# A change to a kernel

A Trainium2 kernel in raw Bass. Each change is traced through the code before it is run; then its result is given, and at the end why.

## The inputs

From the reference program:

~~~python
D_MODEL = 1024
BATCH = 1
SEQ = 512
DEPTH = 2
DEC_BATCH = 1
DEC_SEQ = 32
PAST_LEN = 256
CHUNK = 64
Q_BLOCK = 128
EPS = 1e-6
H_A = 8
A_NOPE = 64
A_ROPE = 32
A_V = 64
Q_LORA = 384
KV_LORA = 256
ROPE_THETA = 10000.0
H_B = 8
D_B = 64
H_C = 8
D_C = 64
H_IDX = 8
D_IDX = 64
TOPK_MAX = 256
NUM_BUCKETS = 32
MAX_DISTANCE = 256
N_BRANCH = 3
MIX_W = 512
D_FF = 2816
IN_SPLITS = (Q_LORA, KV_LORA, A_ROPE,
             H_B * D_B, H_B * D_B, H_B * D_B,
             H_C * D_C, D_C, D_C, H_IDX * D_IDX, D_IDX, H_IDX,
             D_MODEL, D_MODEL, D_MODEL)
IN_OFFSETS = tuple(int(o) for o in np.cumsum(IN_SPLITS)[:-1])
N_IN = int(sum(IN_SPLITS))
kernel_name = 'hybrid_mla_stickbreak_dsa_stream'
_drawn_inputs = setup_inputs
def setup_inputs(seed: int = 0) -> dict:
    key = jax.random.key(seed)
    ks = jax.random.split(key, 24)
    def nrm(k, shape, scale):
        return jax.random.normal(k, shape, jnp.float32) * scale
    def gain(k, shape):
        return 1.0 + 0.02 * jax.random.normal(k, shape, jnp.float32)
    return {
        'x_prompt': nrm(ks[0], (BATCH, SEQ, D_MODEL), 1.0),
        'x_sample': nrm(ks[1], (DEC_BATCH, DEC_SEQ, D_MODEL), 1.0),
        'cache_mla_ckv': nrm(ks[2], (DEPTH, DEC_BATCH, PAST_LEN, KV_LORA), 1.0),
        'cache_mla_krope': nrm(ks[3], (DEPTH, DEC_BATCH, PAST_LEN, A_ROPE), 1.0),
        'cache_sb_k': nrm(ks[4], (DEPTH, DEC_BATCH, PAST_LEN, H_B, D_B), 1.0),
        'cache_sb_v': nrm(ks[5], (DEPTH, DEC_BATCH, PAST_LEN, H_B, D_B), 1.0),
        'cache_dsa_k': nrm(ks[6], (DEPTH, DEC_BATCH, PAST_LEN, D_C), 1.0),
        'cache_dsa_v': nrm(ks[7], (DEPTH, DEC_BATCH, PAST_LEN, D_C), 1.0),
        'cache_dsa_kidx': nrm(ks[8], (DEPTH, DEC_BATCH, PAST_LEN, D_IDX), 1.0),
        'rel_bias': nrm(ks[9], (NUM_BUCKETS, H_C), 0.3),
        'ffn_pre_gain': gain(ks[10], (DEPTH, 2, D_MODEL)),
        'w_ffn_up': nrm(ks[11], (DEPTH, 2, D_MODEL, 2 * D_FF), D_MODEL ** -0.5),
        'w_ffn_down': nrm(ks[12], (DEPTH, 2, D_FF, D_MODEL), D_FF ** -0.5),
        'ffn_post_gain': gain(ks[13], (DEPTH, 2, D_MODEL)),
        'mix_pre_gain': gain(ks[14], (DEPTH, D_MODEL)),
        'w_in': nrm(ks[15], (DEPTH, D_MODEL, N_IN), D_MODEL ** -0.5),
        'mla_q_norm': gain(ks[16], (DEPTH, Q_LORA)),
        'w_mla_uq': nrm(ks[17], (DEPTH, Q_LORA, H_A * (A_NOPE + A_ROPE)), Q_LORA ** -0.5),
        'mla_kv_norm': gain(ks[18], (DEPTH, KV_LORA)),
        'w_mla_ukv': nrm(ks[19], (DEPTH, KV_LORA, H_A * (A_NOPE + A_V)), KV_LORA ** -0.5),
        'w_branch': nrm(ks[20], (DEPTH, N_BRANCH, MIX_W, D_MODEL), MIX_W ** -0.5),
        'w_o': nrm(ks[21], (DEPTH, D_MODEL, D_MODEL), D_MODEL ** -0.5),
        'mix_post_gain': gain(ks[22], (DEPTH, D_MODEL)),
    }
def setup_inputs(seed=0):
    import zlib
    import numpy as np
    out = dict(_drawn_inputs(seed))
    spreads = {}
    factors = {'mla_q_norm': 6.367, 'mla_kv_norm': 2.973}
    for name, (base, spread) in spreads.items():
        noise = np.random.default_rng([zlib.crc32(name.encode()), seed]).standard_normal(out[name].shape)
        drawn = base * np.exp(spread * noise) if base else spread * noise
        out[name] = __import__('jax').numpy.asarray(drawn.astype(out[name].dtype))
    for name, factor in factors.items():
        out[name] = (out[name] * factor).astype(out[name].dtype)
    return out
~~~

## The kernel

This version passes the check below. Parts that the changes do not touch are left out, as marked.

~~~python
import math
from contextlib import ExitStack
import numpy as np
import concourse.bass as bass
from concourse import mybir
F32 = mybir.dt.float32
F32R = mybir.dt.float32r
BF16 = mybir.dt.bfloat16
ALU = mybir.AluOpType
ACT = mybir.ActivationFunctionType
AX_X = mybir.AxisListType.X
P = 128
DEPTH, D, D_FF = 2, 1024, 2816
SEQ, NEW, PAST = 512, 32, 256
TOK = SEQ + NEW
HALF = TOK // 2
NKEY = SEQ + PAST + NEW
KEY_NEW = SEQ + PAST
# ... lines 19 to 23 left out
KD, KF = D // P, D_FF // P
# ... lines 25 to 30 left out
SCALE_A = (64 + 32) ** -0.5
# ... lines 32 to 35 left out
SLOT = 2048
NSLOT = 4
CH_FFN = KF + 2 * KD
CH_MIX = 48
CH_LAYER = 2 * CH_FFN + CH_MIX
assert CH_LAYER % NSLOT == 0
CH_A, CH_M, CH_B = 0, CH_FFN, CH_FFN + CH_MIX
PC_FFN = 2 * KF + 2 * KD
N_IN = 27
PC_MIX = N_IN + 48 + 8
PC_A, PC_M, PC_B = 0, PC_FFN, PC_FFN + PC_MIX
PC_LAYER = 2 * PC_FFN + PC_MIX
PIECE = 1408
T_FFN = (2 * KF + KD) // 2
T_MIX = 26
T_LAYER = 2 * T_FFN + T_MIX
T_A, T_M, T_B = 0, T_FFN, T_FFN + T_MIX
NORMS = {"pre_a": (0, 0, 8), "post_a": (1, 8, 8), "mix": (2, 16, 8), "q": (3, 24, 3), "kv": (4, 27, 2),
         "mix_post": (5, 29, 8), "pre_b": (6, 37, 8), "post_b": (7, 45, 8)}
N_NORM, N_SQ = 8, 53
LAG = 5
QUARTER = TOK // 4
SPREAD = {n: i for i, n in enumerate(("pre_a", "post_a", "mix", "mix_post", "pre_b", "post_b"))}
STEPS = [(p, s) for p in range(4) for s in range(NBLK)] + [(4, 4)]
N_STEP = len(STEPS)
N_PAIR = 10
N_HP = 4
N_BP = N_HP * NBLK
N_BU = N_BP + 3
MASK_AT = [0, 128, 384, 768, 1280]
# ... lines 66 to 72 stand in the diff
    t += [f"kA{i}" for i in range(4)] + [f"vA{i}" for i in range(4)] + ["pad"]
    return t + [f"wo{n}" for n in range(KD)]
MERGES = [(b, n) for b in (1, 0, 2) for n in range(KD)]
N_MERGE = len(MERGES)
FILLS = [[(0, 16), (16, 32), (32, 40), (40, 48), (48, 60), (60, 72)], [(0, 24), (24, 48), (48, 60), (60, 72)]] * 4
FILL = [(n, a, b) for n, spans in enumerate(FILLS) for a, b in spans]
TILES = mixer_tiles()
assert len(TILES) == 2 * T_MIX
TILE = {name: i for i, name in enumerate(TILES)}
V_CHUNKS = 4
LATE_TILES = TILES[8:12] + TILES[14:27]
# ... lines 84 to 90 left out
IN_PIECES = ([(i // 2, (i % 2) * 1024, 1024) for i in range(6)] + [(3 + i, 0, 1024) for i in range(V_CHUNKS)]
# ... lines 92 to 94 left out
PIECE_OF = {t: i for i, t in enumerate(TILES[:6])} | {t: 10 + i for i, t in enumerate(LATE_TILES)} | {f"wo{n}": N_IN + 48 + n for n in range(KD)}
V_DONE = {f"V{i}": i + 1 for i in range(V_CHUNKS - 1)}
VA_KEYS = [(0, 1), (2, 3), (4, 5), (6,)]
def build(nc, d):
    with ExitStack() as ctx:
# ... lines 100 to 103 left out
        PS = ctx.enter_context(nc.psum_tensor("PS", [P, 8, 512], F32))
        xT = sb("xT", [P, KD, TOK])
        uT_at = nc.sbuf_base
        uT = sb("uT", [P, KD, TOK])
        uT_r = nc.alloc_sbuf_tensor_at("uT_r", [P, KD, TOK], F32R, offset=uT_at)
        ring_at = nc.sbuf_base
        ring = sb("ring", [P, NSLOT, SLOT])
        ring_r = nc.alloc_sbuf_tensor_at("ring_r", [P, NSLOT, SLOT], F32R, offset=ring_at)
# ... lines 112 to 115 left out
        rstd = sb("rstd", [P, TOK])
# ... lines 117 to 127 left out
        def region_r(name, at, *shape):
            return nc.alloc_sbuf_tensor_at(name, [P, *shape], F32R, offset=arena_at + 4 * at)
# ... lines 130 to 138 left out
        u_l = region_r("u_l", 2 * KF * TOK, KD, TOK)
        piece_h = region_r("piece_h", (ARENA - 2 * PIECE) // 8 * 8, 2, PIECE)
        piece_f = region_r("piece_f", 30336, 2, 1024)
        gate_s = sq
# ... lines 143 to 148 stand in the diff
        qC = region(4832, 4, TOK)
        qB = region(7008, 4, TOK)
        kB = region(9184, 4, NKEY)
        kr = region(12384, NKEY)
        msk = arena[:, 13536:13536 + 784].bitcast(BF16)
        ckv = region(14320, KKV, NKEY)
        qI = region(15920, 4, SEQ + P)
# ... lines 156 to 164 left out
        vw_f = region(22296, SEQ + P)
# ... lines 166 to 191 left out
        merged = xT
        S = {n: sem(n) for n in (
            "consts_in", "gain_in", "table_out", "table_in", "xnew", "hready", "sq_ready", "sq_used",
            "root", "inv", "spread_first", "spread", "rstd_in", "yscaled", "cache_in", "rows_out", "y_out", "idx_done", "idx_rel", "idx_acc",
            "sel_ready", "lat_ready", "rope_step", "qr_ready", "dve_step", "act_step", "sb_done", "sb_soft",
# ... lines 197 to 203 stand in the diff
        loaded = [sem(f"slot_loaded{i}") for i in range(NSLOT)]
        blk = ctx.enter_context(nc.Block())
        def alone(eng):
            eng.nop(nofuse=True)
        def unit(u):
            return PS[:, 2 * u:2 * u + 2, :]
        def g_of(l, c):
            return gain[:, l, c:c + 1]
# ... lines 212 to 224 left out
        def turn_of(name):
            return T_M + TILE[name] // 2
# ... lines 227 to 234 left out
        def copy_probs(eng, copy, l, c, q):
# ... lines 236 to 238 left out
            tiles = key_tiles(STEPS[q][1])
# ... lines 240 to 245 left out
        def _(sp):
# ... lines 247 to 263 left out
            def ffn(l, ab, t0, c0, after):
                w0 = ab * KF
                with sp.Fori(0, 4) as i:
                    for j in range(4):
                        consumed(l, 1, t0 + i * 4 + j)
                        load(one("w_up", l, w0 + i * 4 + j + 4), 2048, c0 + j)
                for f in range(16, KF - 4):
                    consumed(l, 1, t0 + f)
                    load(one("w_up", l, w0 + f + 4), 2048, c0 + f)
                for f in range(KF - 4, KF):
                    consumed(l, 1, t0 + f)
                    load(one("w_dn", l, ab * 16 + f - KF + 4), 1408, c0 + f)
                with sp.Fori(0, 3) as i:
                    for j in range(4):
                        if j % 2 == 0:
                            consumed(l, j // 2, t0 + KF + i)
                        load(one("w_dn", l, ab * 16 + i * 4 + j + 4), 1408, c0 + KF + j)
                for j in range(4):
                    if after:
                        if j % 2 == 0:
                            consumed(l, j // 2, t0 + KF + 3)
                        after(j, c0 + KF + 12 + j)
# ... lines 286 to 317 left out
        def _(pool):
# ... lines 319 to 322 left out
            def low(l, p0, i, ch, at, n, buf=piece_m):
                pool.wait_ge(S["w_high"], l * PC_LAYER + p0 + i + 1)
                hi, w = buf[:, ch[1], 0:n].bitcast(F32), ring[:, ch[0] % NSLOT, at:at + n]
                nc.gpsimd.tensor_tensor(ring_r[:, ch[0] % NSLOT, at:at + n], w, hi, ALU.subtract).then_inc(S["w_low"], 1)
            def ffn(l, p0, c0):
                for j in range(8):
                    low(l, p0, j, (c0 + j // 2, j % 2), (j % 2) * 1024, 1024, piece_f if j < 2 else piece_h)
                with pool.Fori(0, 4) as i:
                    for j in range(8):
                        low(l, p0, i * 8 + 8 + j, (c0 + j // 2, j % 2), (j % 2) * 1024, 1024, piece_h)
                for j in range(40, 2 * KF):
                    low(l, p0, j, (c0 + j // 2, j % 2), (j % 2) * 1024, 1024, piece_h)
                for j in range(2 * KD):
                    low(l, p0, 2 * KF + j, (c0 + KF + j, j % 2), 0, PIECE, piece_h)
            for l in range(DEPTH):
                ffn(l, PC_A, CH_A)
                if l == 0:
                    pool.wait_ge(S["tab_sb"], 1)
                    pool.dma_start(d["t5"], topw_tab[0:H, :].unsqueeze(1).broadcast_to([H, P, NREL])).then_inc(S["table_out"], 16)
# ... lines 342 to 349 stand in the diff
                pool.wait_ge(S["xnew"], l * 24 + 16)
                alone(pool)
# ... lines 352 to 360 stand in the diff
                    dst = dst.rearrange("l p a b -> p (l a) b" if len(src.shape) == 3 else "l p a b -> p (l a b)")
                    pool.dma_start(dst, src).then_inc(S[out], 16)
# ... lines 363 to 373 stand in the diff
                row("s_kc", kC[0:DH, KEY_NEW:NKEY])
                row("p_vb", VB[:, 0:4, :])
                row("s_vb", VB[0:NEW, 6, :])
                row("p_vc", VC[:, 0:4, :])
                row("s_vc", VC[0:NEW, 6, :])
# ... lines 379 to 381 left out
                pool.dma_start(d["o_kr"][bass.ds(l, 1)].rearrange("l p b -> p (l b)")[:, 0:SEQ], kr[0:ROPE, 0:SEQ]).then_inc(S["rows_out"], 16)
                pool.dma_start(d["o_kr"][bass.ds(l, 1)].rearrange("l p b -> p (l b)")[:, SEQ:TOK], kr[0:ROPE, KEY_NEW:NKEY]).then_inc(S["rows_out"], 16)
# ... lines 384 to 391 left out
                def split(b, o, n):
                    for k in range(4):
                        alone(pool)
                        nc.gpsimd.tensor_copy(o_h[b][:, k, :], o[:, k, :]).then_inc(S["split"], 1)
                    for k in range(4):
                        pool.wait_ge(S["split"], l * 16 + n + k + 1)
                        nc.gpsimd.tensor_tensor(o_l[b][:, k, :], o[:, k, :], o_h[b][:, k, :].bitcast(F32), ALU.subtract).then_inc(S["split"], 1)
# ... lines 399 to 439 left out
        def _(pe):
            mm = nc.tensor.matmul
# ... lines 442 to 444 left out
            pe.sem_inc(S["root"], 1)
# ... lines 446 to 474 left out
            def spread(l, norm):
                pe.wait_ge(S["inv"], l * N_NORM + NORMS[norm][0] + 1)
                n = l * len(SPREAD) + SPREAD[norm]
                for half in range(2):
                    for bank in (6, 7):
                        j = 2 * (bank - 6) + half
                        ins = mm(PS[:, bank, QUARTER * half:QUARTER * half + QUARTER], ones[32 * j:32 * j + 1, :],
                                 root_q[32 * j:32 * j + 1, :], start=half == 0, stop=True, skip_group_check=True)
                        if half == 0:
                            ins.then_inc(S["spread_first"], 1)
                    if half == 0:
                        pe.wait_ge(S["spread_first"], 2 * n + 2)
                        alone(pe)
                ins.then_inc(S["spread"], 1)
            def square_sum(l, norm, k):
                j, q0, K = NORMS[norm]
                if k == 0 and norm != "kv":
                    pe.wait_ge(S["root"], l * N_NORM + j + 1)
                pe.wait_ge(S["sq_ready"], l * N_SQ + q0 + k + 1)
                if norm == "kv" and k == 0:
                    pe.wait_ge(S["idx_rel"], l * 32 + 34)
                if norm in SPREAD:
                    sum_quarters(sq[:, k % 2, :], k == 0, k == K - 1).then_inc(S["sq_used"], 1)
                    return
                for b in range(2):
                    ins = mm(PS[:, (6 if norm == "kv" else 4) + b, 0:HALF], ones, sq[:, (k + (norm == "kv")) % 2, HALF * b:HALF * b + HALF],
                             start=k == 0, stop=k == K - 1)
                ins.then_inc(S["sq_used"], 1)
# ... lines 503 to 510 left out
            def split_product(l, u, piece, hs, w_l, x_h, x_l, first=True, last=True, buf=piece_m):
                K = len(x_h)
                pe.wait_ge(S["w_high"], piece + 1)
                for k in range(K):
                    w = buf[:, hs, k * P:(k + 1) * P]
                    for n, x in enumerate((x_h, x_l)):
                        for b in range(2):
                            mm(PS[:, 2 * u + b, 0:HALF], w, x[k][:, HALF * b:HALF * b + HALF],
                               start=first and k == 0 and n == 0, stop=False)
                pe.wait_ge(S["w_low"], piece + 1)
                for k in range(K):
                    for b in range(2):
# ... lines 523 to 529 stand in the diff
                            before(k)
                        pe.wait_ge(S[ready[0]], ready[1] + k + 1)
                        for g in range(2):
                            if k == 0:
# ... lines 534 to 540 stand in the diff
                        spread(l, spread_at_end)
                    if k >= LAG:
                        q = k - LAG
                        for g in range(2):
# ... lines 545 to 551 stand in the diff
            def ffn(l, t0, c0, p0, pre, post, h0):
                u_h, u_lo = [uT_r[:, k, 0:TOK] for k in range(KD)], [u_l[:, k, :] for k in range(KD)]
                def up(f, ch):
                    for g in range(2):
                        open_tile(l, g, t0 + f)
                        split_product(l, g, l * PC_LAYER + p0 + f * 2 + g, g, ring_r[:, ch % NSLOT, g * 1024:g * 1024 + 1024],
                                      u_h, u_lo, buf=piece_h)
# ... lines 559 to 567 left out
                pe.wait_ge(vacated[1], l * T_LAYER + t0 + 11 + 2)
                def down(u, turn, n, ch):
                    open_tile(l, u, turn)
                    for kh in range(2):
                        if kh and u == 0:
                            pe.wait_ge(vacated[1], l * T_LAYER + t0 + KF + 2)
                        split_product(l, u, l * PC_LAYER + p0 + 2 * KF + n * 2 + kh, kh, ring_r[:, (ch + kh) % NSLOT, :],
                                      [act_h[:, 11 * kh + k, :] for k in range(11)], [act_l[:, 11 * kh + k, :] for k in range(11)],
                                      first=kh == 0, last=kh == 1, buf=piece_h)
                alone(pe)
                with pe.Fori(0, 2) as i:
                    for j in range(4):
# ... lines 580 to 588 stand in the diff
                    t = TILE[name]
                    open_tile(l, t % 2, T_M + t // 2)
                    product(t % 2, steps, **kw)
                def split_tile(name, x_h, x_l, chunk_of, at):
                    t, piece = TILE[name], PIECE_OF[name]
                    open_tile(l, t % 2, T_M + t // 2)
                    split_product(l, t % 2, l * PC_LAYER + PC_M + piece, (piece if piece < N_IN else piece - N_IN) % 2, ring_r[:, (ch + chunk_of) % NSLOT, at:at + 1024],
# ... lines 596 to 605 stand in the diff
                banks = [2 * (TILE[f"v{s // 2}"] % 2) + s % 2 for s in range(4)] + [4]
                pe.wait_ge(S["hready"], l * 24 + 16)
                for n in range(2):
                    open_tile(l, TILE[f"v{n}"] % 2, turn_of(f"v{n}"))
                for i in range(4):
                    piece = 6 + i
                    slot, at, _ = IN_PIECES[piece]
                    w_h, w_l = piece_m[:, piece % 2, :], ring_r[:, (ch + slot) % NSLOT, at:at + 1024]
                    pe.wait_ge(S["w_high"], l * PC_LAYER + PC_M + piece + 1)
# ... lines 615 to 619 left out
                    pe.wait_ge(S["w_low"], l * PC_LAYER + PC_M + piece + 1)
                    for s in range(5):
                        for kk in range(2):
                            k, n = 2 * i + kk, slice(512 * kk, 512 * kk + 512)
                            ins = mm(PS[:, banks[s], :], tokens(uT_r, k, s), w_l[:, n], start=False, stop=k == KD - 1)
                        if i == 3 and s == 1:
                            ins.then_inc(done[TILE["v0"] % 2], 1)
                    ins.then_inc(S["v_step"] if i < 3 else done[TILE["v1"] % 2], 1)
                    if i == 0:
                        pe.wait_ge(vacated[TILE["vw"] % 2], l * T_LAYER + turn_of("vw") + 3)
                        alone(pe)
                        for s in range(5):
# ... lines 632 to 637 stand in the diff
                    pe.wait_ge(S["idx_rel"], l * 32 + 2 * p + 2)
                    for e in range(2):
                        mm(PS[:, 6 + e, 0:w], qI[64 * e:64 * e + 64, h // 2, P * s:P * s + P], kI[64 * e:64 * e + 64, k0:k0 + w],
                           start=True, stop=True).then_inc(S["idx_done"], 1)
# ... lines 642 to 650 left out
                for name in ("v0", "v1", "kB2", "kB3"):
                    pe.wait_ge(vacated[TILE[name] % 2], l * T_LAYER + turn_of(name) + 3)
# ... lines 653 to 702 left out
            def tile_span(l, name, x_h, x_l, at, a, e):
                t, piece = TILE[name], l * PC_LAYER + PC_M + PIECE_OF[name]
                u, hs = t % 2, PIECE_OF[name] % 2
                w_l = ring_r[:, (CH_M + at[0]) % NSLOT, at[1]:at[1] + 1024]
# ... lines 707 to 722 left out
            def merge_span(l, m, u, a, e):
                b = MERGES[m][0]
                piece = l * PC_LAYER + PC_M + N_IN + 2 * m
                w_l = ring_r[:, (CH_M + 20 + m) % NSLOT, :]
                for i in range(a, e):
                    gate = i < 48
                    j, K = (i, KD) if gate else (i - 48, 4)
                    x_h, x_l = (uT_r, u_lm) if gate else (o_h[b], o_l[b])
# ... lines 731 to 836 left out
            def attend(l, c):
# ... lines 838 to 890 left out
                def values(q):
# ... lines 892 to 898 left out
                    tiles = key_tiles(s)
                    for hp in range(1 if s < 4 else 4):
                        for t, (_, m, at, vt) in enumerate(tiles):
                            for e in range(2):
                                h = 2 * p + e if s < 4 else 2 * hp + e
                                hv = DH * h if c == 0 else 0
                                if s < 4:
                                    cols, pt = slice(P * s, P * s + P), probT[n % 2][0:m, e, at:at + P]
                                else:
                                    i = at + NEW * (h % 4)
                                    cols, pt = slice(NEW * hp, NEW * hp + NEW), probT[n % 2][0:m, h // 4, i:i + NEW]
# ... lines 910 to 937 left out
        def _(act):
# ... lines 939 to 942 left out
            def square(l, norm, k, src, scale=1.0):
                act.wait_ge(S["sq_used"], l * N_SQ + NORMS[norm][1] + k + 1)
                b = (k + (norm == "kv")) % 2
                A(sq[:, b, :] if len(src.shape) == 2 else sq[:, b, :].rearrange("p (a b) -> p a b", a=2),
                  src, ACT.Square, scale=scale).then_inc(S["sq_ready"], 1)
            def root(l, norm, dst=rstd[:], bank=4):
                j, q0, K = NORMS[norm]
                act.wait_ge(S["sq_used"], l * N_SQ + q0 + K + 2)
                if norm in SPREAD:
                    A(root_q, PS[:, 4, 0:QUARTER], ACT.Sqrt, scale=1.0 / (K * P), bias=eps_c[:]).then_inc(S["root"], 1)
# ... lines 953 to 969 stand in the diff
            def first_high(l, c0):
                high(c0, 0, 0, 0, 1024, l, piece_f)
                high(c0, 0, 1, 1024, 1024, l, piece_f)
            def ffn(l, t0, c0, pre, post, v, following):
# ... lines 974 to 979 left out
                for k in range(KD):
                    act.wait_ge(S["xnew"], l * 24 + v * 8 + k + 1)
                    A(uT_r[:, k, 0:TOK], xT[:, k, :], ACT.Copy, scale=g_of(l, c + k)).then_inc(S["u_high"], 1)
# ... lines 983 to 1021 left out
                for n in range(KD):
# ... lines 1023 to 1025 left out
                    if n < KD - 1:
                        act.wait_ge(S["half_read"], q * KD + n + 1)
# ... lines 1028 to 1031 left out
                    square(l, post, n, unit(u)[:, :, 0:HALF])
                    A(y_f[:, n, :].rearrange("p (a b) -> p a b", a=2), unit(u)[:, :, 0:HALF], ACT.Copy).then_inc(vacated[u], 1)
                root(l, post)
            def mixer(l):
# ... lines 1036 to 1056 stand in the diff
                    u = unit_of(name) if at_hand else evac(name)
                    A(dst[:, 0:HALF], PS[:, 2 * u, 0:HALF], ACT.Copy)
                    A(dst[:, HALF:SEQ], PS[:, 2 * u + 1, 0:SEQ - HALF], ACT.Copy)
                    A(dst[:, KEY_NEW:NKEY], PS[:, 2 * u + 1, SEQ - HALF:HALF], ACT.Copy).then_inc(vacated[u], 1)
# ... lines 1061 to 1074 stand in the diff
                        to = dst[DH * e:DH * e + DH]
                        A(to[:, 0:HALF], PS[r:r + DH, 2 * u, 0:HALF], ACT.Copy)
# ... lines 1077 to 1085 stand in the diff
                vw = PS[:, 5, :].rearrange("p (s n) -> p s n", s=4)
                A(VC[:, 0:4, :], vw[:, :, 0:DH], ACT.Copy)
                A(wI[:, 0:4, :], vw[:, :, 96:96 + H], ACT.Copy)
                A(VC[:, 6, :], PS[:, 6, 0:DH], ACT.Copy)
                A(wI[:, 4, :], PS[:, 6, 96:96 + H], ACT.Copy)
                for i in range(1, 3):
                    act.wait_ge(S["v_step"], l * 3 + i + 1)
                    high_in(8 + i)
                for n in range(2):
# ... lines 1095 to 1098 left out
                    A(VB[:, 2 * n:2 * n + 2, :], unit(u), ACT.Copy).then_inc(vacated[u], 1)
# ... lines 1100 to 1209 left out
            def attend(l, c):
                dst = (qAn, qC)[c]
                def softmax(q):
# ... lines 1213 to 1217 left out
                    for e in range(2):
                        ins = A(x[:, e, 0:w], PS[:, e, 0:w] if c == 0 else x[:, e, 0:w], ACT.Exp,
                                scale=SCALE_A if c == 0 else 1.0, bias=nbias[:, b, e:e + 1], accum_out=sums[:, b, e:e + 1])
# ... lines 1221 to 1262 left out
        def _(dve):
# ... lines 1264 to 1274 left out
            halves = lambda v: v.rearrange("p (a b) -> p a b", a=2)
            def invert(l, norm, r=rstd[:]):
# ... lines 1277 to 1279 left out
                dve.wait_ge(S["inv"], l * N_NORM + j + 1)
            def rstd_of(l, norm):
                invert(l, norm, root_q)
                dve.wait_ge(S["spread"], l * len(SPREAD) + SPREAD[norm] + 1)
            def pre_norm(l, norm, v, u_f, u_lo):
                rstd_of(l, norm)
                c0 = NORMS[norm][1]
                def rest(k):
                    dve.wait_ge(S["u_high"], (l * 3 + v) * KD + k + 1)
                    V.tensor_tensor(u_lo[:, k, 0:TOK], u_f[:, k, 0:TOK], uT_r[:, k, 0:TOK].bitcast(F32), ALU.subtract).then_inc(S["hready"], 1)
                for k in range(KD):
                    V.scalar_tensor_tensor(out=halves(u_f[:, k, 0:TOK]), in0=halves(xT[:, k, :]), scalar=g_of(l, c0 + k),
                                           in1=unit(3)[:, :, 0:HALF], op0=ALU.mult, op1=ALU.mult).then_inc(S["u_norm"], 1)
                    if k:
                        rest(k - 1)
                rest(KD - 1)
            def split_input(l, pre, n_y, k):
# ... lines 1297 to 1302 stand in the diff
                    dve.wait_ge(S["sq_ready"], l * N_SQ + c0 + k + 1)
                    if k:
                        dve.wait_ge(S["sq_used"], l * N_SQ + c0 + k + 2)
                    ins = V.tensor_tensor(rstd[:], rstd[:], sq[:, k % 2, :], ALU.add) if k else V.tensor_copy(rstd[:], sq[:, 0, :])
                    ins.then_inc(S["sq_used"], 1)
                rstd_of(l, norm)
                def scale(k):
                    V.scalar_tensor_tensor(out=halves(y[:, k, :]), in0=halves(y[:, k, :]), scalar=g_of(l, c0 + k),
                                           in1=unit(3)[:, :, 0:HALF], op0=ALU.mult, op1=ALU.mult).then_inc(S["yscaled"], 1)
                def add(k):
# ... lines 1313 to 1315 left out
                    V.scalar_tensor_tensor(out=xT[:, k, :], in0=y[:, k, :], scalar=0.5 if half else 1.0, in1=xT[:, k, :],
                                           op0=ALU.mult, op1=ALU.add).then_inc(S["xnew"], 1)
# ... lines 1318 to 1335 left out
            def ffn(l, t0, pre, post, n_y, then):
                q = l * 2 + n_y // 2
                invert(l, pre, root_q)
                dve.wait_ge(S["rstd_in"], q + 1)
                def gated(f, j):
                    g, up = gate_s[:, j, :], unit(1)[:, :, 0:HALF]
                    filled(l, 0, t0 + f)
                    dve.wait_ge(vacated[1], l * T_LAYER + t0 + f + 1)
                    V.tensor_tensor(halves(g), unit(0)[:, :, 0:HALF], halves(rstd[:]), ALU.mult).then_inc(vacated[0], 1)
                    dve.wait_ge(S["silu_done"], q * KF + f + 1)
                    V.tensor_tensor(g, g, rstd[:], ALU.mult).then_inc(S["gate_step"], 1)
                    hi = act_h[:, bass.ds(f, 1)].rearrange("p o n -> p (o n)")
                    lo = act_l[:, bass.ds(f, 1)].rearrange("p o n -> p (o n)")
                    filled(l, 1, t0 + f)
                    dve.wait_ge(S["gate_step"], q * 3 * KF + f * 3 + 1)
                    V.tensor_tensor(halves(hi), halves(g), up, ALU.mult).then_inc(S["gate_step"], 1)
                    V.tensor_tensor(halves(g), halves(g), up, ALU.mult).then_inc(S["gate_step"], 1)
                    dve.wait_ge(S["gate_step"], q * 3 * KF + f * 3 + 3)
                    V.tensor_tensor(lo, g, hi.bitcast(F32), ALU.subtract).then_inc(vacated[1], 1)
                alone(dve)
                with dve.Fori(0, KF // 2) as i:
                    gated(i * 2, 0)
                    gated(i * 2 + 1, 1)
# ... lines 1359 to 1366 stand in the diff
                    a = acc[:, ACC_AT[s]:ACC_AT[s] + w]
                    for h in range(H):
                        dve.wait_ge(S["idx_rel"], l * 32 + i + 3)
                        if h == 0:
                            V.tensor_scalar(a, rel[:, i % 2, 0:w], wI[:, s, h:h + 1], None, ALU.mult).then_inc(S["idx_acc"], 1)
# ... lines 1372 to 1413 left out
                V.tensor_copy(o_h[2][:], qC).then_inc(S["split_c"], 1)
                dve.wait_ge(S["split_c"], l * 2 + 1)
                V.tensor_tensor(o_l[2][:], qC, o_h[2][:].bitcast(F32), ALU.subtract).then_inc(S["split_c"], 1)
# ... lines 1417 to 1419 left out
            def merge(l, m):
                halves = lambda v: v.rearrange("p (a b) -> p a b", a=2)
# ... lines 1422 to 1474 left out
            def branch_b(l):
# ... lines 1476 to 1480 left out
                for u in range(N_BU):
# ... lines 1482 to 1487 left out
                    if u < N_BP and u % 4 in (1, 2):
                        before = sb_s[:, :, 0:256] if u % 4 == 1 else sb_s[:, :, 896:1280]
# ... lines 1490 to 1497 left out
            def attend(l, c):
# ... lines 1499 to 1502 left out
                def bias(q):
# ... lines 1504 to 1528 left out
                    V.tensor_scalar(nbias[:, b, :], mx[:, b, :], -SCALE_A if c == 0 else -1.0, None, ALU.mult).then_inc(S["bias_ready"], 1)
# ... lines 1530 to 1541 left out
            for k in range(KD):
                dve.wait_ge(x_in[k], 16)
                alone(dve)
                dve.sem_inc(S["xnew"], 1)
# ... lines 1546 to 1552 stand in the diff
DVE_STEPS = (1 + 1 + 2 + sum(2 * (k // 8) - 1 + 7 for k in (TOPK, TOPK, TOPK, TOPK_S)) + 1
             + N_STEP * (1 + 2))
def t5_buckets():
# ... lines 1556 to 1582 left out
def kernel(**inputs):
# ... lines 1584 to 1587 left out
    onehot, cst, ropes = shape_constants()
    at = np.concatenate([[0], np.cumsum([384, 256, 32, 512, 512, 512, 512, 64, 64, 512, 64, 8, 1024, 1024, 1024])])
    part = {n: np.arange(at[i], at[i + 1]) for i, n in enumerate(
# ... lines 1591 to 1597 stand in the diff
    def tiles(w, n):
        k = w.shape[1]
        return w.reshape(L, k, P, n, P).transpose(0, 3, 2, 1, 4).reshape(L, n, P, k * P)
# ... lines 1601 to 1666 left out
    return tuple(np.ascontiguousarray(v) for v in (
        y[None, :SEQ], y[None, SEQ:], *group("p", slice(0, SEQ)), *group("s", slice(SEQ, TOK))))
~~~

## The check

Each version is built for the chip and then run in the instruction-level simulator with its race detector on. The run must end, and the outputs must be finite and agree with the reference within bounds. A version can fail by a data race, a semaphore race, a deadlock, NaN or inf, wrong values, a read of memory that it has not written, or a refusal by the build. The simulator fills memory that was never written with NaN and refuses most reads of bytes that still belong to an earlier tile. The race detector takes semaphore waits and drains, with what follows from them, as order. Queue order serves between TensorE's matmuls and transposes, except in the row-tile case below; on another engine it does not order a compute instruction's write after an earlier compute instruction's read, whatever the distance. It also counts as data races, when nothing orders them, two engines on one PSUM bank and 32-partition quadrant, reads included; two matmuls from different row tiles of one tiling mode into one bank and quadrant; and two Pool instructions in which different Q7 cores both read or both write the same 16 partitions, the cores being counted from each operand's start partition. A wait on an engine's compute instruction covers its earlier compute instructions. Most reads of SBUF or PSUM bytes last written under another tensor's name are refused, padding included.

## Change 1, to the kernel above

~~~diff
--- before.py
+++ after.py
@@ -66,7 +66,7 @@
 MASK_W = [128, 256, 384, 512, W_S]
 ACC_AT = {1: 1024, 2: 1280, 4: 1664, 3: 2176}
 def mixer_tiles():
-    t = ["qI0", "qI1", "kk", "qI2", "qI3", "vw", "v0", "v1"]
+    t = ["qI0", "qI1", "qI2", "qI3", "kk", "vw", "v0", "v1"]
     t += [f"qC{i}" for i in range(4)] + ["kr", "krs"] + [f"ql{i}" for i in range(KQ)] + [f"kv{i}" for i in range(KKV)]
     t += [f"qB{i}" for i in range(4)] + [f"kB{i}" for i in range(4)]
     t += [f"uq{i}" for i in range(4)] + ["qr0", "qs0", "qr1", "qs1"]
@@ -143,6 +143,8 @@
         piece_m = region_r("piece_m", ARENA - 2048, 2, 1024)
         u_norm_m = region(23448, KD, TOK)
         u_lm = region_r("u_lm", 23448, KD, TOK)
+        raw_h = region_r("raw_h", 4832, KD, TOK)
+        raw_l = region_r("raw_l", 9184, KD, TOK)
         VB = region(0, 7, 512)
         VC = region(3584, 7, DH)
         kC = region(4032, NKEY)
@@ -197,7 +199,8 @@
             "sb_sp_ready", "sb_cum", "sb_later", "sb_a_ready", "sb_pv", "sb_out", "s_done", "s_read", "bias_ready", "probs_ready",
             "pt_done", "pt_copied", "pv_done", "rinv_ready", "norm_ready", "branch_out", "t5_in01", "t5_in2", "t5_in3", "t5s_in",
             "merge_ready", "merge_step", "gate_done", "gate_out", "br_done", "br_out", "x_saved", "x_back", "init_ready", "tab_ps", "tab_sb", "u_norm", "u_high",
-            "w_high", "w_low", "half_read", "gate_step", "v_step", "split", "split_c", "vw_turned", "rows_ki", "silu_done", "ropes_in", "masks_ready")}
+            "w_high", "w_low", "half_read", "gate_step", "v_step", "split", "split_c", "vw_turned", "rows_ki", "silu_done", "ropes_in", "masks_ready",
+            "raw_high", "raw_low", "rstd_mix", "qi_scaled")}
         done = [sem("tile_done0"), sem("tile_done1")]
         vacated = [sem("tile_vacated0"), sem("tile_vacated1")]
         x_in = [sem(f"x_in{k}") for k in range(KD)]
@@ -342,8 +345,8 @@
                 def lows(a, b):
                     for i in range(a, b):
                         ch, at, n = IN_PIECES[i]
-                        low(l, PC_M, i, (CH_M + ch, i % 2), at, n, piece_f if i < 2 else piece_m)
-                lows(0, 2)
+                        low(l, PC_M, i, (CH_M + ch, i % 2), at, n, piece_f if i in (0, 1, 4, 5) else piece_m)
+                lows(0, 4)
                 def cached(dst, name):
                     pool.dma_start(dst, d[name][bass.ds(l, 1)].rearrange(
                         "l p a b -> p (l a) b" if len(dst.shape) == 3 else "l p a b -> p (l a b)")).then_inc(S["cache_in"], 16)
@@ -352,9 +355,7 @@
                 cached(kI[:, SEQ:KEY_NEW], "c_kidx")
                 cached(kC[:, SEQ:KEY_NEW], "c_dsk")
                 cached(VC[:, 4:6, :], "c_dsv")
-                cached(kB[:, :, SEQ:KEY_NEW], "c_sbk")
                 cached(VB[:, 4:6, :], "c_sbv")
-                cached(kr[:, SEQ:KEY_NEW], "c_kr")
                 cached(ckv[:, :, SEQ:KEY_NEW], "c_ckv")
                 def row(name, src, out="rows_out"):
                     dst = d[name][bass.ds(l, 1)]
@@ -363,11 +364,16 @@
                 def evacuated(name):
                     pool.wait_ge(vacated[TILE[name] % 2], l * T_LAYER + turn_of(name) + 3)
                     alone(pool)
-                lows(2, 5)
+                lows(4, 5)
+                pool.wait_ge(done[1], l * T_LAYER + turn_of("qI3") + 1)
+                alone(pool)
+                cached(kB[:, :, SEQ:KEY_NEW], "c_sbk")
+                cached(kr[:, SEQ:KEY_NEW], "c_kr")
+                lows(5, 7)
                 evacuated("kk")
                 row("p_ki", kI[0:DH, 0:SEQ], "rows_ki")
                 row("s_ki", kI[0:DH, KEY_NEW:NKEY], "rows_ki")
-                lows(5, 12)
+                lows(7, 12)
                 evacuated("v0")
                 evacuated("v1")
                 row("p_kc", kC[0:DH, 0:SEQ])
@@ -523,7 +529,48 @@
                         ins = mm(PS[:, 2 * u + b, 0:HALF], w_l[:, k * P:(k + 1) * P], x_h[k][:, HALF * b:HALF * b + HALF],
                                  start=False, stop=last and k == K - 1)
                 ins.then_inc(done[u] if last else S["half_read"], 1)
-            def first_pair(l, piece, w_l, x_h, x_l, ready, buf, before=None, spread_at_end=None):
+            def opening(l, piece, high, low, x_h, x_l, ready_h, ready_l, norm, early):
+                tiles = [(0, (0, 1)), (1, (0, 1))] + [(2, (1,))] * early
+                def part(g, b, w, x, k, start, stop):
+                    return mm(PS[:, 2 * g + b, 0:HALF], w[:, k * P:k * P + P], x[k][:, HALF * b:HALF * b + HALF], start=start, stop=stop)
+                for k in range(KD + LAG):
+                    if k < KD:
+                        pe.wait_ge(S[ready_h[0]], ready_h[1] + k + 1)
+                        for g, spans in tiles:
+                            if k == 0:
+                                pe.wait_ge(S["w_high"], piece + g + 1)
+                            for b in spans:
+                                part(g, b, high[g], x_h, k, k == 0, False)
+                        square_sum(l, norm, k)
+                        pe.wait_ge(S[ready_l[0]], ready_l[1] + k + 1)
+                        for g, spans in tiles:
+                            for b in spans:
+                                part(g, b, high[g], x_l, k, False, False)
+                    if k == KD + LAG - 2:
+                        pe.wait_ge(S["tab_sb"], 1)
+                        spread(l, norm)
+                    if k >= LAG:
+                        q = k - LAG
+                        for g, spans in tiles:
+                            if q == 0:
+                                pe.wait_ge(S["w_low"], piece + g + 1)
+                            for b in spans:
+                                ins = part(g, b, low[g], x_h, q, False, q == KD - 1)
+                            if q == KD - 1 and g < 2:
+                                ins.then_inc(done[g], 1)
+                rest = (0,) if early else (0, 1)
+                pe.wait_ge(S["root"], l * N_NORM + NORMS[norm][0] + 2)
+                pe.wait_ge(S["w_high"], piece + 3)
+                for k in range(KD):
+                    for n, x in enumerate((x_h, x_l)):
+                        for b in rest:
+                            part(2, b, high[2], x, k, k == 0 and n == 0, False)
+                pe.wait_ge(S["w_low"], piece + 3)
+                for k in range(KD):
+                    for b in rest:
+                        ins = part(2, b, low[2], x_h, k, False, k == KD - 1)
+                ins.then_inc(done[0], 1)
+            def first_pair(l, piece, w_l, x_h, x_l, ready, buf, before=None, spread_at_end=None, units=(0, 1)):
                 for k in range(KD + LAG):
                     if k < KD:
                         if before:
@@ -534,7 +581,7 @@
                                 pe.wait_ge(S["w_high"], piece + g + 1)
                             for n, x in enumerate((x_h, x_l)):
                                 for b in range(2):
-                                    mm(PS[:, 2 * g + b, 0:HALF], buf[:, g, k * P:(k + 1) * P], x[k][:, HALF * b:HALF * b + HALF],
+                                    mm(PS[:, 2 * units[g] + b, 0:HALF], buf[:, g, k * P:(k + 1) * P], x[k][:, HALF * b:HALF * b + HALF],
                                        start=k == 0 and n == 0, stop=False)
                     if k == KD + LAG - 2 and spread_at_end:
                         pe.wait_ge(S["tab_sb"], 1)
@@ -545,7 +592,7 @@
                             if q == 0:
                                 pe.wait_ge(S["w_low"], piece + g + 1)
                             for b in range(2):
-                                ins = mm(PS[:, 2 * g + b, 0:HALF], w_l[g][:, q * P:(q + 1) * P], x_h[q][:, HALF * b:HALF * b + HALF],
+                                ins = mm(PS[:, 2 * units[g] + b, 0:HALF], w_l[g][:, q * P:(q + 1) * P], x_h[q][:, HALF * b:HALF * b + HALF],
                                          start=False, stop=q == KD - 1)
                             if q == KD - 1:
                                 ins.then_inc(done[g], 1)
@@ -580,9 +627,6 @@
                         down(j % 2, t0 + KF + j // 2 + i * 2, i * 4 + j, c0 + KF + 2 * j)
                 sum_partitions(l, post)
             def mixer(l):
-                for k in range(KD):
-                    square_sum(l, "mix", k)
-                spread(l, "mix")
                 ch = CH_M
                 u_h, u_lo = [uT_r[:, k, :] for k in range(KD)], [u_lm[:, k, :] for k in range(KD)]
                 def tile(name, steps, **kw):
@@ -596,10 +640,15 @@
                                   x_h, x_l)
                 for g in range(2):
                     open_tile(l, g, T_M)
-                first_pair(l, l * PC_LAYER + PC_M, [ring_r[:, ch % NSLOT, g * 1024:g * 1024 + 1024] for g in range(2)], u_h, u_lo, ("hready", l * 24 + 8),
-                           piece_f)
-                for i in range(2, 6):
-                    split_tile(TILES[i], u_h, u_lo, IN_PIECES[i][0], IN_PIECES[i][1])
+                r_h, r_l = [raw_h[:, k, :] for k in range(KD)], [raw_l[:, k, :] for k in range(KD)]
+                opening(l, l * PC_LAYER + PC_M, (piece_f[:, 0, :], piece_f[:, 1, :], piece_m[:, 0, :]),
+                        (ring_r[:, ch % NSLOT, 0:1024], ring_r[:, ch % NSLOT, 1024:2048], ring_r[:, (ch + 1) % NSLOT, 0:1024]),
+                        r_h, r_l, ("raw_high", l * KD), ("raw_low", l * KD), "mix", True)
+                split_tile("qI3", r_h, r_l, IN_PIECES[3][0], IN_PIECES[3][1])
+                for name in ("qI0", "qI2"):
+                    pe.wait_ge(vacated[0], l * T_LAYER + turn_of(name) + 3)
+                first_pair(l, l * PC_LAYER + PC_M + 4, [ring_r[:, (ch + 2) % NSLOT, g * 1024:g * 1024 + 1024] for g in range(2)], u_h, u_lo,
+                           ("hready", l * 24 + 8), piece_f, units=(0, 2))
                 def tokens(x, k, s):
                     at = P * s if s < 4 else TOK - P
                     return x[:, k, at:at + P]
@@ -632,6 +681,7 @@
                             ins = nc.tensor.transpose(PS[:, 5 + s // 4, P * (s % 4):P * (s % 4) + P], vw_f[:, P * s:P * s + P], ident)
                         ins.then_inc(S["vw_turned"], 1)
                 pe.wait_ge(S["cache_in"], (l * N_CACHE + N_CACHE) * 16)
+                pe.wait_ge(S["qi_scaled"], l * 5 + 5)
                 for p in range(16):
                     s, h = 1 + p // 4, 2 * (p % 4)
                     k0, w = keys(s)
@@ -953,17 +1003,8 @@
                     return
                 A(dst.rearrange("p (a b) -> p a b", a=2), PS[:, bank:bank + 2, 0:HALF], ACT.Sqrt, scale=1.0 / (K * P),
                   bias=eps_c[:]).then_inc(S["root"], 1)
-            def pre_norm(l, norm, v):
-                for k in range(KD):
-                    act.wait_ge(S["xnew"], l * 24 + v * 8 + k + 1)
-                    square(l, norm, k, xT[:, k, :])
-                root(l, norm)
             def filled(l, u, turn):
                 act.wait_ge(done[u], l * T_LAYER + turn + 1)
-            def high_input(l, u):
-                for k in range(KD):
-                    act.wait_ge(S["u_norm"], l * KD + k + 1)
-                    A(uT_r[:, k, :], u[:, k, :], ACT.Copy).then_inc(S["u_high"], 1)
             def high(ch, i, hs, at, n, l, buf=piece_m):
                 act.wait_ge(loaded[ch % NSLOT], (l * (CH_LAYER // NSLOT) + ch // NSLOT + i + 1) * 16)
                 A(buf[:, hs, 0:n], ring[:, ch % NSLOT, at:at + n], ACT.Copy).then_inc(S["w_high"], 1)
@@ -1036,21 +1077,27 @@
                 def high_in(i):
                     if i < N_IN:
                         ch, at, n = IN_PIECES[i]
-                        high(CH_M + ch, 0, i % 2, at, n, l)
+                        high(CH_M + ch, 0, i % 2, at, n, l, piece_f if i in (4, 5) else piece_m)
                     elif N_IN + 48 <= i < N_IN + 48 + KD:
                         ch, at, n = OUT_PIECES[i - N_IN - 48]
                         high(CH_M + ch, 0, (i - N_IN) % 2, at, n, l)
                 high_in(2)
                 high_in(3)
-                pre_norm(l, "mix", 1)
-                high_input(l, u_norm_m)
+                for k in range(KD):
+                    act.wait_ge(S["xnew"], l * 24 + 8 + k + 1)
+                    A(raw_h[:, k, :], xT[:, k, :], ACT.Copy, scale=g_of(l, NORMS["mix"][1] + k)).then_inc(S["raw_high"], 1)
+                    square(l, "mix", k, xT[:, k, :])
+                root(l, "mix")
+                def high_input(k):
+                    act.wait_ge(S["u_norm"], l * KD + k + 1)
+                    A(uT_r[:, k, :], u_norm_m[:, k, :], ACT.Copy).then_inc(S["u_high"], 1)
                 def unit_of(name):
                     return TILE[name] % 2
                 def evac(name):
                     t = TILE[name]
                     u = t % 2
                     filled(l, u, T_M + t // 2)
-                    if name in PIECE_OF and PIECE_OF[name] > 1:
+                    if name in PIECE_OF and PIECE_OF[name] > 3:
                         high_in(PIECE_OF[name] + 2)
                     return u
                 def to_keys(name, dst, at_hand=False):
@@ -1061,14 +1108,24 @@
                 def to_queries(name, dst, scale=1.0, at_hand=False):
                     u = unit_of(name) if at_hand else evac(name)
                     A(dst.rearrange("p (a b) -> p a b", a=2), unit(u)[:, :, 0:HALF], ACT.Copy, scale=scale).then_inc(vacated[u], 1)
-                def to_blocks(name, dst):
-                    u = evac(name)
+                def to_blocks(name, dst, u):
+                    e = evac(name)
                     A(dst[:, 0:HALF], PS[:, 2 * u, 0:HALF], ACT.Copy)
                     A(dst[:, HALF:SEQ], PS[:, 2 * u + 1, 0:SEQ - HALF], ACT.Copy)
                     A(dst[:, SEQ:SEQ + P].rearrange("p (a b) -> p a b", a=4),
-                      PS[:, 2 * u + 1, SEQ - HALF:HALF].unsqueeze(1).broadcast_to([P, 4, NEW]), ACT.Copy).then_inc(vacated[u], 1)
-                to_blocks("qI0", qI[:, 0, :])
-                to_blocks("qI1", qI[:, 1, :])
+                      PS[:, 2 * u + 1, SEQ - HALF:HALF].unsqueeze(1).broadcast_to([P, 4, NEW]), ACT.Copy).then_inc(vacated[e], 1)
+                high_input(0)
+                to_blocks("qI1", qI[:, 1, :], 1)
+                high_input(1)
+                to_blocks("qI0", qI[:, 0, :], 0)
+                high_in(4)
+                high_input(2)
+                high_in(5)
+                high_input(3)
+                to_blocks("qI2", qI[:, 2, :], 2)
+                for k in range(4, KD):
+                    high_input(k)
+                to_blocks("qI3", qI[:, 3, :], 1)
                 u = evac("kk")
                 for r, dst in ((0, kI), (DH, kC)):
                     for e in range(2):
@@ -1077,9 +1134,7 @@
                         A(to[:, HALF:SEQ], PS[r:r + DH, 2 * u + 1, 0:SEQ - HALF], ACT.Copy)
                         ins = A(to[:, KEY_NEW:NKEY], PS[r:r + DH, 2 * u + 1, SEQ - HALF:HALF], ACT.Copy)
                 ins.then_inc(vacated[u], 1)
-                to_blocks("qI2", qI[:, 2, :])
-                to_blocks("qI3", qI[:, 3, :])
-                to_blocks("vw", vw_f)
+                to_blocks("vw", vw_f, 2)
                 act.wait_ge(S["v_step"], l * 3 + 1)
                 high_in(8)
                 act.wait_ge(S["vw_turned"], l + 1)
@@ -1297,6 +1352,10 @@
                 dve.wait_ge(S["u_high"], (l * 3 + n_y) * KD + k + 1)
                 V.scalar_tensor_tensor(out=u_l[:, k, :], in0=xT[:, k, :], scalar=g_of(l, NORMS[pre][1] + k),
                                        in1=uT_r[:, k, 0:TOK].bitcast(F32), op0=ALU.mult, op1=ALU.subtract).then_inc(S["hready"], 1)
+            def split_raw(l, k):
+                dve.wait_ge(S["raw_high"], l * KD + k + 1)
+                V.scalar_tensor_tensor(out=raw_l[:, k, :], in0=xT[:, k, :], scalar=g_of(l, NORMS["mix"][1] + k),
+                                       in1=raw_h[:, k, :].bitcast(F32), op0=ALU.mult, op1=ALU.subtract).then_inc(S["raw_low"], 1)
             def post_norm(l, norm, y, half, n_y, then=None):
                 c0 = NORMS[norm][1]
                 for k in range(KD - 1):
@@ -1359,8 +1418,18 @@
                 post_norm(l, post, y_f, True, n_y, then)
             def mixer(l):
                 pre_norm(l, "mix", 1, u_norm_m, u_lm)
+                V.tensor_copy(halves(rstd[:]), unit(3)[:, :, 0:HALF]).then_inc(S["rstd_mix"], 1)
+                dve.wait_ge(done[1], l * T_LAYER + turn_of("qI3") + 1)
                 for dst, src in ((ident_b, ident), (sb_mask_b, sb_mask), (chunk_mask_b, chunk_mask)):
                     V.tensor_copy(dst[:], src).then_inc(S["masks_ready"], 1)
+                dve.wait_ge(S["rstd_mix"], l + 1)
+                dve.wait_ge(vacated[0], l * T_LAYER + turn_of("qI2") + 3)
+                dve.wait_ge(vacated[1], l * T_LAYER + turn_of("qI3") + 3)
+                x = qI[:, :, 0:SEQ]
+                V.tensor_tensor(x, x, rstd[:, 0:SEQ].unsqueeze(1).broadcast_to([P, 4, SEQ]), ALU.mult).then_inc(S["qi_scaled"], 1)
+                for i in range(4):
+                    x = qI[:, i, SEQ:SEQ + P].rearrange("p (a b) -> p a b", a=4)
+                    V.tensor_tensor(x, x, rstd[:, SEQ:TOK].unsqueeze(1).broadcast_to([P, 4, NEW]), ALU.mult).then_inc(S["qi_scaled"], 1)
                 i = 0
                 for s in range(1, 5):
                     w = MASK_W[s]
@@ -1546,7 +1615,7 @@
                 split_input(0, "pre_a", 0, k)
             for l in range(DEPTH):
                 count[0] = 0
-                ffn(l, T_A, "pre_a", "post_a", 0, None)
+                ffn(l, T_A, "pre_a", "post_a", 0, lambda k: split_raw(l, k))
                 mixer(l)
                 ffn(l, T_B, "pre_b", "post_b", 2, (lambda k: split_input(l + 1, "pre_a", 0, k)) if l + 1 < DEPTH else None)
                 assert count[0] == per, count[0]
@@ -1591,7 +1660,7 @@
         ["ql", "kv", "kr", "qb", "kb", "vb", "qc", "kc", "vc", "qi", "ki", "wi", "ga", "gb", "gc"])}
     swap = np.concatenate([np.arange(16, 32), np.arange(16)])
     none = np.full(P, at[-1])
-    cols = np.concatenate([part["qi"][:256], part["ki"], part["kc"], part["qi"][256:], part["vc"], part["kr"], part["wi"], none[:24],
+    cols = np.concatenate([part["qi"], part["ki"], part["kc"], part["vc"], part["kr"], part["wi"], none[:24],
                            part["qc"], part["ql"], part["kv"], part["qb"], part["kb"], none])
     w_in = a["w_in"].reshape(L, KD, P, -1)
     w_in = np.concatenate([w_in, np.zeros((L, KD, P, 1), np.float32)], axis=3)
~~~

### Trace

**Step 1. Hunks in order.**
- `mixer_tiles`: qI2, qI3 become tiles 2, 3 and kk becomes tile 4. vw stays 5.
- New F32R regions: raw_h at 4832, raw_l at 9184.
- New semaphores: raw_high, raw_low, rstd_mix, qi_scaled.
- Pool: lows split 0-4, 4-5, 5-7, 7-12. Pieces 4, 5 are read from piece_f. The kB and kr cache DMAs move behind `done[1]` of qI3.
- PE: new `opening` (banks 0-3, 5, then 4). `first_pair` gains `units`. The mixer starts on raw operands and puts kk and vw in units 0 and 2. A qi_scaled wait precedes the index products.
- ACT: raw_h plus squares, `high_input` one k at a time, qI2 and vw evacuated from unit 2.
- DVE: `split_raw`, a copy of unit 3 to rstd, masks delayed, qI scaled.
- Host: column order of w_in.

**Step 2. Tile order and columns.** The host now gives qi (512 columns, four tiles), ki+kc (kk), then vc (64), kr (32), wi (8), 24 zeros (vw). The vw evacuation reads columns 0:64 and 96:104, which still fit. Tile t has unit counter t%2 and turn T_M+t//2: qI2 gives (0, T_M+1), qI3 (1, T_M+1), kk (0, T_M+2), vw (1, T_M+2). PE increments done[0], done[1], done[0], done[1], and `first_pair` then adds one to each. Counts agree.

**Step 3. Do the raw regions hit live data?** raw_h is 8*544 = 4352 words, 4832..9184. raw_l is 9184..13536. msk starts at 13536. They cover qC, qB, kB, kr (ends 13184) and parts of act_h and act_l. ACT writes raw_h[0] after `xnew >= l*24+9`. By then all eight down products have been evacuated and squared, so PE no longer reads act_h or act_l. y_f is written while down still reads all 22 rows of both, so it cannot lie there. kB and kr are loaded after `done[1] >= turn_of("qI3")+1`, and qI3 is the last raw reader. The mask copies take the same wait. The left-out regions (ropes, kI) cannot be checked.

**Step 4. Pieces.** ACT emits highs 0, 1 (piece_f), 2, 3 (piece_m), 4, 5 (piece_f) after evacuating qI1 and qI0, then 6 at kk and 7 at vw. High 4 overwrites piece_f[0]: PE's last read of it precedes done[0], and PE had waited for low 0, so Pool's read is covered too. High 6 overwrites piece_m[0], last read for qI2, which is before kk is filled. Pool's order is low 4, wait qI3, low 5. PE needs low 5 only inside `first_pair`, after qI3, so no cycle arises.

**Step 5. Opening, by k.** k=0: raw_high ≥ 1, products to banks 0-3 and 5, the square sum into bank 4, raw_low ≥ 1, then the x_l products. k=5: low q=0 joins, after w_low pieces 0-2. k=11: `spread` waits for inv, which needs root, which needs all eight sums; these were issued by k=7. k=12: q=7 increments done[0] and done[1]. ACT square(k) needs sums through k-2, which need raw_low only through k-3. `split_raw(k)` needs raw_high k alone. No circular wait is seen.
Is bank 4 free when qI2's first half begins? PE waits `root >= l*N_NORM + 4`. The semaphore starts at 1 and mix is norm 2, so 4 means ACT has read bank 4. Bank 5 keeps its own start at k=0 and is untouched by the square sums.

**Step 6. Units for kk and vw.** vacated starts at 2, so turn t evacuated means t+3. The waits for qI0 (T_M+3) and qI2 (T_M+4) free units 0 and 2. qI2's evacuation increments vacated[0], which is right. v1's opening must wait for vw's vacate, as the old code needed for banks 2-3; that also frees bank 4 for the V product.

**Step 7. Scaling.** DVE waits for rstd_mix and both vacates, multiplies qI in five instructions, and PE waits `l*5+5`. rstd is positive, and raw times rstd equals the normalised product. Tokens and the four replicated 32-column blocks match `rstd[:, SEQ:TOK]`. Operands are fp32 in SBUF, legal for VectorE. The rstd copy has one PSUM input, also legal.

**Step 8. Who still reads unit 3?** The new line is `V.tensor_copy(halves(rstd[:]), unit(3)[:, :, 0:HALF]).then_inc(S["rstd_mix"], 1)`. It reads banks 6 and 7 on all partitions. It comes after `pre_norm`, so after `rest(7)`, whose increment brings hready to l*24+16.
The next writer of bank 6 is PE in the V loop at i == 0: `transpose(PS[:, 5 + s // 4, ...])`, where s=4 gives bank 6, columns 0:128. Does anything PE has waited for follow the copy?
- `hready >= l*24+16`: incremented by the instruction before the copy, not by it. A wait covers only earlier instructions.
- `vacated[1] >= turn_of("vw")+3`: from ACT. Between u_norm and the vw evacuation ACT waits on u_norm, done and loaded. The last u_norm precedes the copy.
- `w_low` for piece 6: from Pool, which waited on w_high, xnew and done[1], none incremented after the copy.
- `loaded` for chunk CH_M+3: by slot arithmetic it is issued by `after` at the end of the ffn.
- rstd_mix: only DVE waits on it.
- qi_scaled: follows the copy, but PE waits for it below the transposes, before the index products.
- masks_ready: no printed wait on it stands ahead of the transposes.

So nothing printed orders the DVE read before the PE write. Before the change, the last DVE reads of unit 3 were the eight `scalar_tensor_tensor` instructions, covered by u_norm and hready; the copy is one read beyond that cover. The Trainium skill's PSUM page says to guard by bank × quadrant with a semaphore, and here engines, bank, quadrants and even columns overlap.

**Step 9. Can it be excused by time?** The copy normally finishes long before V starts, so values are probably right. The race detector counts semaphore order, and elapsed time gives none. `alone(pe)` is a nop on PE and brings no DVE tick. The left-out lines 615-619 sit between the high wait and the low loop and have just the size of the high products' loops.

**Step 10. Forecast.** No earlier fault was found: counts, piece buffers and the moved cache loads close. The first expected failure is the unordered pair on bank 6, DVE's rstd copy against PE's fifth vw transpose, in layer 0. The residual doubt is an unseen wait inside a helper such as `open_tile`. A data race is forecast.

Verdict before the run: it fails with a data race (chance of passing: 9 in 100).

### Result

The version failed with a data race.

~~~text
PsumBankConflict: PSUM bank conflict (core 0): PE WRITE(PS) and the earlier DVE READ(PS) both use PSUM bank 6, partitions 0-31, and nothing orders them: the earlier instruction is DVE instruction #170 and engine PE is only synchronized with DVE instructions through #169.
Prior Instruction I-20218 : DVE TensorCopy out=[dt.float32@rstd_set:[[544, 128], [1, 544]]] in=[dt.float32@PS_set+3072:[[4096, 128], [512, 2], [1, 272]]]  update:S[rstd_mix]++1
Current Instruction I-3493 :  PE Matmult out=[dt.float32@PS_set+3072:[[4096, 128], [1, 128]]] in=[dt.float32@cst_set+384:[[1024, 128], [1, 128]], dt.float32@arena_set+22808:[[35400, 128], [1, 128]]] start_tensor_calc=True stop_tensor_calc=True is_transpose=True tile_size=(128, 128) tile_position=(0, 0)  update:S[vw_turned]++1
~~~

## Trying a fix

Step 8 found this fault. DVE #170 is the `rstd_mix` copy; `hready` brings PE only to #169, `rest(7)`. I-3493 is the s == 4 transpose into bank 6. PE needs a wait on `rstd_mix` before the transposes; bank 7's first later writers, the index products, already follow `qi_scaled`.

~~~diff
--- before.py
+++ after.py
@@ -677,4 +677,5 @@
                     if i == 0:
                         pe.wait_ge(vacated[TILE["vw"] % 2], l * T_LAYER + turn_of("vw") + 3)
+                        pe.wait_ge(S["rstd_mix"], l + 1)
                         alone(pe)
                         for s in range(5):
~~~

The copy increments `rstd_mix` once per layer, so `l + 1` puts DVE #170 before every transpose. DVE issues it before waiting for qI3's `done[1]`, and its inputs precede the `hready` count PE already awaits, so no cycle arises. No count or space changes. The remaining risk is a later fault hidden so far: `rstd` reused by a left-out root, or left-out regions meeting the longer use of `piece_f`. A pass is likelier than not. Chance of passing: 80 in 100.

The patched version passed the check.

The pass confirms that the wait closes the bank 6 race and that no further fault was hidden behind it in the check; the patched version was not run on a chip. The patch cures the fault and undoes no line of the change. It gives up only the freedom of the transposes, and of what PE issues after them, to run beside the copy. The same wait next to PE's `hready` wait before the V loop would also do, but would hold the V products for i == 0 too.

## Why change 1 failed

The deciding rule is in the check's text and in the Trainium skill's PSUM page: two engines on one bank and quadrant need a semaphore between them, reads included. Before the change, the last DVE reads of unit 3 in `pre_norm` preceded the `hready` increments that PE waits for.

On a chip an overlap would raise PSUM_COLLISION and could corrupt rstd. PE must first finish kk and vw, await ACT's evacuation and issue the V products for i == 0, so the copy has very likely ended. Whether they ever overlap is not run.

The trace in hindsight. The forecast was right. Step 8 decided it by listing PE's waits before the transposes, and step 10 named the right engine pair, bank and the fifth transpose. Step 3 (place of y_f), step 6 (`open_tile`), step 8 (`loaded`) and step 9 (size of left-out lines) rested on unprinted code. The result settles step 10's doubt about a hidden wait ahead of the transposes. The patched version's pass shows that the check finds no fault in the raw regions, the piece buffers or the moved cache loads. The trace named no second fault.

To carry over. When a change adds a PSUM read after the last instruction whose semaphore other engines wait for, find the next access by each other engine, read or write, to each bank and quadrant it reads, and check that a wait ahead of that access reaches the new read itself, directly or through another engine, and not only its predecessor.
